# A change to a kernel

A Trainium2 kernel in raw Bass. Each change is traced through the code before it is run; then its result is given, and at the end why.

## The inputs

From the reference program:

~~~python
D_MODEL = 2048
BATCH = 1
SEQ = 512
DEPTH = 1
PLE_DIM = 256
D_CONV = D_MODEL // 2
CONV_K = 3
D_REC = D_MODEL // 2
HG_HEAD_DIM = 128
HG_HEADS = D_REC // HG_HEAD_DIM
HG_VDIM = D_REC // HG_HEADS
CHUNK = 64
EPS = 1e-6
LB_FLOOR = 1e-30
IN_SPLITS = [D_CONV, D_CONV, D_CONV, D_CONV,
             D_REC, D_REC, D_REC, D_REC,
             D_MODEL, D_MODEL]
IN_COLS = sum(IN_SPLITS)
ATTN_WIDTH = D_MODEL // 2
HEAD_DIM_ATTN = 128
N_HEADS_ATTN = ATTN_WIDTH // HEAD_DIM_ATTN
DILATION_PATTERNS = ((128, 1), (512, 4), (2048, 16))
RET_WIDTH = D_MODEL // 2
N_HEADS_RET = 4
RET_V_DIM = RET_WIDTH // N_HEADS_RET
RET_QK_DIM = RET_V_DIM // 2
RET_CHUNK = 128
MIX_WIDTH = ATTN_WIDTH + RET_WIDTH
IN_SPLIT_SIZES = (ATTN_WIDTH, ATTN_WIDTH, ATTN_WIDTH, ATTN_WIDTH,
                  N_HEADS_RET * RET_QK_DIM, N_HEADS_RET * RET_QK_DIM, RET_WIDTH, RET_WIDTH)
IN_PROJ_WIDTH = sum(IN_SPLIT_SIZES)
NORM_EPS = 1e-6
MASK_VALUE = -1e30
_drawn_inputs = setup_inputs
def setup_inputs(seed=0):
    out = dict(first_inputs(seed))
    for name, value in second_inputs(seed + 1).items():
        if name != "x":
            out[name + "_2"] = value
    return out
def setup_inputs(seed=0):
    import zlib
    import numpy as np
    out = dict(_drawn_inputs(seed))
    spreads = {}
    factors = {'norm_mix_g': 3.964,
     'hg_norm_g': 8.0,
     'ple_norm_g': 8.0,
     'final_norm_g': 2.703,
     'norm_gain_2': 8.0,
     'b_ada_2': 3.572,
     'final_gain_2': 2.844}
    for name, (base, spread) in spreads.items():
        noise = np.random.default_rng([zlib.crc32(name.encode()), seed]).standard_normal(out[name].shape)
        drawn = base * np.exp(spread * noise) if base else spread * noise
        out[name] = __import__('jax').numpy.asarray(drawn.astype(out[name].dtype))
    for name, factor in factors.items():
        out[name] = (out[name] * factor).astype(out[name].dtype)
    return out
~~~

## The kernel

This version passes the check below. Parts that the changes do not touch are left out, as marked.

~~~python
from collections import deque
import numpy as np
import concourse.bass as bass
from concourse import mybir
F32 = mybir.dt.float32
F32R = mybir.dt.float32r
F16 = mybir.dt.float16
U16 = mybir.dt.uint16
ALU = mybir.AluOpType
ACT = mybir.ActivationFunctionType
S = 512
D = 2048
# ... lines 13 to 18 left out
NRAW, NSPL = 4, 3
# ... lines 20 to 29 left out
class Signal:
    def __init__(self, nc, name, by=1):
        self.sem, self.by, self.n, self.at = nc.alloc_semaphore(name), by, 0, {}
    def step(self, *events):
        self.n += self.by
        for e in events:
            assert e not in self.at, e
            self.at[e] = self.n
        return self.by
class Engine:
    def __init__(self, e):
        self.e, self.met, self.table = e, {}, None
    def wait_ge(self, signal, value):
        if self.met.get(signal, 0) < value:
            self.e.wait_ge(signal.sem, value)
            self.met[signal] = value
# ... lines 46 to 79 left out
def idle(n):
    for _ in range(n):
        yield
class Turns:
    def __init__(self):
        self.chores, self.specials, self.pace, self.owed = deque(), deque(), 1.0, 0.0
# ... lines 86 to 99 left out
    def finish(self, queue):
        while queue:
            yield from self.piece(queue)
# ... lines 103 to 110 left out
def _plan():
    cg, bg, xa, za, q, fl, iv, og = [1024 * i for i in range(8)]
# ... lines 113 to 115 left out
    for half in range(2):
        for name, c in (("fl", fl), ("q", q), ("iv", iv), ("cg", cg), ("xa", xa), ("bg", bg), ("za", za)):
            add((name, half), "w_in", 0, 16, c + 512 * half)
    for half in range(2):
# ... lines 120 to 149 left out
LASTU = range(FIRST["out", 3], len(UNITS))
# ... lines 151 to 159 stand in the diff
    return min(n + AHEAD if n or k else 0, len(UNITS) - 1) + 1
def lo_upto(n, k):
    return hi_upto(n, k) if n < 2 else min(hi_upto(n, k), n + AHEAD + k % 2)
def load_upto(n, k):
    return min(lo_upto(n, k) + NRAW, len(UNITS))
def feed_upto(k, nk, ahead):
    return min((k if k < 2 else k - k % 2 + 1) + 1 + ahead, nk)
def build(nc, xT, pT, vec, logits, cst, masks, ident, w_in, w_a, w_b, w_o, w_gate, w_proj,
# ... lines 168 to 170 left out
    T, A, V, G, Y = (Engine(e) for e in (nc.tensor, nc.scalar, nc.vector, nc.gpsimd, nc.sync))
    base = 16512
    def sb(name, shape, dt, at):
        return nc.alloc_sbuf_tensor_at(name, [128] + shape, dt, offset=base + at)
# ... lines 175 to 177 left out
    XH = sb("XH", [16, 512], F32R, 40960)
    XL = sb("XL", [16, 512], F32R, 73728)
    C0 = 106496
# ... lines 181 to 185 left out
    VV = sb("V", [NVEC], F32, C0 + 3072)
# ... lines 187 to 189 left out
    W0 = C0 + 3680 + 4 * NVEC
# ... lines 191 to 194 left out
    def high_of(m):
# ... lines 196 to 220 stand in the diff
            return [(dense, ("unit", KEPT[0] - 1))]
        return [(dense, ("unit", m - NSPL))] * (m >= NSPL)
    def vcol(name, j):
        a, w = VEC[name]
        assert j < w
        return VV[:, a + j:a + j + 1]
# ... lines 227 to 229 left out
    bank = [nc.alloc_psum_tensor(f"bank{i}", [128, 512], F32) for i in range(8)]
    dense = Signal(nc, "dense_matmuls")
    side = Signal(nc, "side_matmuls")
    hi = Signal(nc, "weights_hi")
    lo = Signal(nc, "weights_lo")
    xhi = Signal(nc, "operand_hi")
    xlo = Signal(nc, "operand_lo")
    ev_a = Signal(nc, "bank_read_by_act")
    ev_d = Signal(nc, "bank_read_by_dve")
    act = Signal(nc, "act_work")
    dve = Signal(nc, "dve_work")
    pool = Signal(nc, "pool_work")
# ... lines 242 to 249 stand in the diff
    o_turned = Signal(nc, "heads_turned_by_sync", 16)
    o_turned2 = Signal(nc, "heads_turned_by_gpsimd", 16)
    spilled = Signal(nc, "x3_spilled", 16)
    ya_spilled = Signal(nc, "ya_spilled", 16)
# ... lines 254 to 259 left out
    banks = {}
# ... lines 261 to 269 left out
        banks[key] = b
# ... lines 271 to 275 left out
    def pe_dense(name, xh, xl, ready, swap=False, kmap=None, fed=False, cols=slice(0, 512)):
        nk = NK[name]
        mine = take(4, 0, NDENSE)
        banks[name] = mine
# ... lines 280 to 282 left out
        for k in range(nk):
# ... lines 284 to 291 left out
            for q, i, parts in work:
# ... lines 293 to 301 left out
                for j in parts:
# ... lines 303 to 312 left out
                    first, final = q == 0 and j == 0, q == nk - 1 and j == 2
# ... lines 314 to 322 left out
    def act_dense(name, feed=None, ahead=2):
        for k in range(NK[name]):
            n = FIRST[name] + k // 2
            while made["hi"] < hi_upto(n, k):
                m = made["hi"]
                made["hi"] += 1
                if m == 0:
                    yield from feed.upto(1)
                    A.wait_ge(ld["w0"], (yield ld["w0"], 0))
                    nc.scalar.copy(WH[:, 0, 0], RAW[:, 0, 0]).then_inc(hi.sem, hi.step("first"))
                    A.wait_ge(raw[0], (yield raw[0], 0))
                    nc.scalar.copy(WH[:, 0, 1], RAW[:, 0, 1]).then_inc(hi.sem, hi.step(0))
                    continue
                A.wait_ge(raw[m % NRAW], (yield raw[m % NRAW], m))
                for signal, event in split_free(m):
                    A.wait_ge(signal, (yield signal, event))
# ... lines 339 to 346 stand in the diff
                nc.scalar.copy(high_of(m), RAW[:, m % NRAW]).then_inc(hi.sem, hi.step(m))
# ... lines 348 to 352 left out
    def dve_dense(name, feed=None, ahead=2):
        for k in range(NK[name]):
            n = FIRST[name] + k // 2
            while made["lo"] < lo_upto(n, k):
                m = made["lo"]
                made["lo"] += 1
                if m == 0:
                    yield from feed.upto(1)
                    for k2, event in ((0, "first"), (1, 0)):
                        V.wait_ge(hi, (yield hi, event))
                        nc.vector.tensor_tensor(WL[:, 0, k2], RAW[:, 0, k2], WH[:, 0, k2].bitcast(F32), ALU.subtract
                                                ).then_inc(lo.sem, lo.step(event))
# ... lines 365 to 377 stand in the diff
                for signal, event in split_free(m):
                    V.wait_ge(signal, (yield signal, event))
                nc.vector.tensor_tensor(low_of(m), RAW[:, m % NRAW], high_of(m).bitcast(F32),
                                        ALU.subtract).then_inc(lo.sem, lo.step(m))
                if m + 1 in LASTU:
                    V.wait_ge(raw[(m + 1) % NRAW], (yield raw[(m + 1) % NRAW], m + 1))
# ... lines 384 to 430 left out
    def token_block(which, u):
        return {"11": (XH[:, u, FIRST_HALF], XL[:, u, FIRST_HALF]),
# ... lines 433 to 441 stand in the diff
        gone = [held[b] for b in mine]
        for i, b in enumerate(mine):
            held[b] = (ev_d if i else ev_a, (name, i))
        for u in range(8):
            n = FIRST[name] + u
            w = (n - SEVEN[0]) % 3
# ... lines 448 to 468 left out
    def gate_index(name):
        return name[1] + 4 * (name[0] == "gb")
    def quarter(out, half, tokens):
        return out[:, 2 * half:2 * half + 2, 256 * tokens:256 * tokens + 256]
    def seven_out_dve(name):
        out = OUT7[gate_index(name) % 2]
        product = {which: bank[banks[name][i]][:, :].rearrange("p (j t) -> p j t", j=2) for i, which in enumerate(PRODUCTS)}
# ... lines 476 to 502 stand in the diff
        if n < 2:
            A.wait_ge(o_spilled, (yield o_spilled, 0))
        else:
# ... lines 506 to 576 stand in the diff
            ins.then_inc(side.sem, side.step(event))
# ... lines 578 to 628 left out
    ST = sb("ST", [3, 128], F32, W0 + 89856)
# ... lines 630 to 635 stand in the diff
        A.wait_ge(ld["vec"], (yield ld["vec"], 0))
        for k in range(16):
            A.wait_ge(xload[k], (yield xload[k], 0))
            nc.scalar.activation(XH1[:, k], X0[:, k], ACT.Copy, scale=vcol("mix_g", k)
                                 ).then_inc(xhi.sem, xhi.step(("raw", k)))
# ... lines 641 to 660 left out
                op0=ALU.mult, op1=ALU.subtract).then_inc(xlo.sem, xlo.step(("raw", k)))
# ... lines 662 to 744 left out
    def forget_act(half):
        c0 = 4 * half
# ... lines 747 to 801 left out
        c0 = 4 * half
# ... lines 803 to 850 left out
        half = hh // 4
# ... lines 852 to 901 left out
            ins.then_inc(side.sem, side.step(("sums", hh)))
# ... lines 903 to 940 left out
        half = hh // 4
# ... lines 942 to 990 left out
    def hgrn_dve(i, hh):
        half = hh // 4
# ... lines 993 to 1026 left out
        def take_across(lev):
# ... lines 1028 to 1031 left out
            for odd in range(2):
                for p in range(2):
                    if lev == 6:
                        y, rows, cols, at = 64 * p + 32 * odd, slice(64 * p, 64 * p + 32), 64 * p + 32, 0
                    else:
                        y, rows, cols, at = 64 * odd + 32 * p, slice(32 * p, 32 * p + 32), 64, 64
                    src = b[y:y + 32, at:at + 2 * w].rearrange("p (c t) -> p c t", c=2)
                    dst = ATD[rows, odd::2, cols:cols + w]
# ... lines 1040 to 1153 left out
    def hgrn_sp(hh):
# ... lines 1155 to 1158 left out
        yield from turn_head(Y, nc.sync, hh, o_turned, BLOCKS[:8])
        yield
    YH = sb("YH", [8, 512], F32R, W0)
    YL = sb("YL", [8, 512], F32R, W0 + 16384)
# ... lines 1163 to 1173 stand in the diff
    def conv_dve(half):
        for i in range(4):
            j = 4 * half + i
            V.wait_ge(ev_d, (yield ev_d, (("xa", half), i)))
            nc.vector.tensor_scalar(YA[:, j], CGB[:, i, 0:512], vcol("conv", j), None, ALU.mult
# ... lines 1179 to 1185 left out
            nc.vector.scalar_tensor_tensor(out=YA[:, j], in0=CGB[:, i, 2:514], scalar=vcol("conv", 16 + j),
                                           in1=YA[:, j], op0=ALU.mult, op1=ALU.add
# ... lines 1188 to 1193 stand in the diff
            if i > 1:
                A.wait_ge(dve, (yield dve, ("silu", name, i - 2)))
# ... lines 1196 to 1218 stand in the diff
        for k in range(len(made_by)):
# ... lines 1220 to 1222 left out
            nc.scalar.copy(dst[:, k], src[:, k]).then_inc(xhi.sem, xhi.step((tag, k)))
            yield
    def split_dve(tag, dst, src, high, n):
        for k in range(n):
# ... lines 1227 to 1229 left out
            nc.vector.tensor_tensor(dst[:, k], src[:, k], high[:, k].bitcast(F32), ALU.subtract
                                    ).then_inc(xlo.sem, xlo.step((tag, k)))
# ... lines 1232 to 1234 left out
    GATES_GONE = [(dense, ("unit", SEVEN[-1]))] * 8
    O_GONE = [(dense, ("unit", FIRST["wb", 3] + j // 2)) for j in range(8)] + GATES_GONE
# ... lines 1237 to 1309 stand in the diff
        V.wait_ge(dve, (yield dve, ("ada", 191)))
# ... lines 1311 to 1322 left out
    AC = sb("AC", [2, 512], F32, W0 + 45056)
    GT = sb("GT", [4, 512], F32, W0 + 81920)
# ... lines 1325 to 1434 left out
    YY = sb("Y", [16, 512], F32, W0 + 32768)
# ... lines 1436 to 1636 left out
        half, j = h // 4, h % 4
# ... lines 1638 to 1654 left out
        half, j = h // 4, h % 4
# ... lines 1656 to 1858 left out
        turns = pe_turns
# ... lines 1860 to 1865 left out
        for half in range(2):
# ... lines 1867 to 1904 left out
        for half in range(2):
# ... lines 1906 to 1910 left out
        for half in range(2):
# ... lines 1912 to 1995 left out
    def act_program():
        turns = act_turns
# ... lines 1998 to 2002 left out
        for half in range(2):
# ... lines 2004 to 2028 left out
            for i in range(4):
                A.wait_ge(dense, (yield dense, (("cg", half), i)))
                A.wait_ge(dve, (yield dve, ("lf", half, 3)))
                nc.scalar.copy(CGB[:, i, 2:], bank[banks["cg", half][i]][:, :]
                               ).then_inc(ev_a.sem, ev_a.step((("cg", half), i)))
            yield from act_dense(("xa", half))
# ... lines 2035 to 2049 stand in the diff
                    turns.chores.append(idle(7))
# ... lines 2051 to 2058 stand in the diff
            yield from act_dense(("wa", g), None if g else ya_feed, 4)
        m_feed = Feed(split_act("m", XH, M, M_MADE, O_GONE))
        for g in range(4):
            if g == 3:
                turns.chores.append(rows_of(m_feed, 16))
            yield from act_dense(("wb", g))
        yield from m_feed.upto(8)
        for g in range(4):
# ... lines 2067 to 2072 stand in the diff
                    nc.scalar.copy(PH[:, k], PR[:, k]).then_inc(xhi.sem, xhi.step(("p", k)))
            for i in range(4):
                j = 4 * g + i
                A.wait_ge(ev_d, (yield ev_d, (("wo", g), i)))
                if j == 0:
                    dst = AC[:, 0]
                    A.wait_ge(xlo, (yield xlo, ("o", 7)))
                else:
                    dst = GT[:, i]
# ... lines 2082 to 2087 left out
        turns.pace = 1.0
# ... lines 2089 to 2112 left out
                                     ).then_inc(ev_a.sem, ev_a.step((("gate", g), i)))
# ... lines 2114 to 2146 left out
        for half in range(2):
# ... lines 2148 to 2157 left out
        for half in range(2):
# ... lines 2159 to 2252 left out
                             ).then_inc(act.sem, act.step("s3"))
# ... lines 2254 to 2327 left out
            nc.sync.dma_start(ov[:, k:k + n], XO[:, k:k + n]).then_inc(stored.sem, stored.step(("early", k)))
# ... lines 2329 to 2380 left out
    def dve_program():
        turns = dve_turns
# ... lines 2383 to 2389 left out
        for half in range(2):
# ... lines 2391 to 2422 left out
                                        ).then_inc(ev_d.sem, ev_d.step((("bg", half), i)))
# ... lines 2424 to 2438 stand in the diff
                    turns.chores.append(idle(7))
# ... lines 2440 to 2447 stand in the diff
            yield from dve_dense(("wa", g), None if g else ya_feed, 4)
            for i in range(4):
                V.wait_ge(dense, (yield dense, (("wa", g), i)))
                V.wait_ge(ld[f"sga{g}"], (yield ld[f"sga{g}"], 0))
                nc.vector.tensor_tensor(M[:, 4 * g + i], M[:, 4 * g + i], bank[banks["wa", g][i]][:, :], ALU.mult
                                        ).then_inc(ev_d.sem, ev_d.step((("wa", g), i)))
        m_feed = Feed(split_dve("m", XL, M, XH, 16))
        for g in range(4):
# ... lines 2456 to 2458 left out
            for i in range(4):
                j = 4 * g + i
                V.wait_ge(dense, (yield dense, (("wb", g), i)))
                V.wait_ge(ld["sgb"], (yield ld["sgb"], g))
# ... lines 2463 to 2465 left out
                V.wait_ge(ev_d, (yield ev_d, (("wa", g), i)))
                nc.vector.tensor_tensor(M[:, j], M[:, j], SG[:, i], ALU.add).then_inc(dve.sem, dve.step(("m", j)))
# ... lines 2468 to 2482 stand in the diff
        turns.pace = 1.0
# ... lines 2484 to 2526 left out
        for half in range(2):
# ... lines 2528 to 2532 left out
        for half in range(2):
# ... lines 2534 to 2576 left out
    def pool_program():
# ... lines 2578 to 2580 left out
        for hh in range(8):
            if hh:
                G.wait_ge(act, (yield act, ("low", hh - 1, 8)))
                nc.gpsimd.memset(RR[:, :], 0.0).then_inc(pool.sem, pool.step(("r", hh)))
                yield from turn_keys(G, nc.gpsimd, hh - 1, keys_turned2, BLOCKS[8:])
                yield from turn_head(G, nc.gpsimd, hh - 1, o_turned2, BLOCKS[8:])
            else:
# ... lines 2588 to 2595 stand in the diff
                G.wait_ge(pool, (yield pool, ("acc1", j - 1)))
            nc.gpsimd.tensor_tensor(AC[:, 0], AC[:, 0], GT[:, j % 4], ALU.add
                                    ).then_inc(pool.sem, pool.step(("acc1", j)))
        for j in range(1, 12):
            for u in range(2):
                G.wait_ge(act, (yield act, ("sq2u", u, j)))
# ... lines 2602 to 2609 left out
                            ).then_inc(ld["cst"].sem, ld["cst"].step("first"))
        nc.gpsimd.dma_start(CM[:, :, :], cst[:, 2 * TOEP:].rearrange("p (a b) -> p a b", a=3)
                            ).then_inc(ld["cst"].sem, ld["cst"].step(0))
# ... lines 2613 to 2625 left out
    def sp():
        turns = sp_turns
# ... lines 2628 to 2643 left out
        for half in range(2):
# ... lines 2645 to 2674 left out
        def reload_rest():
# ... lines 2676 to 2679 left out
            for n in (6, 7):
                Y.wait_ge(gates_spilled[n % 2], (yield gates_spilled[n % 2], n))
            nc.sync.dma_start(O[:, :, :], o_dram).then_inc(ld["o"].sem, ld["o"].step(0))
            yield from idle(4)
            Y.wait_ge(xlo, (yield xlo, ("ya", 7)))
# ... lines 2685 to 2690 stand in the diff
            yield
            Y.wait_ge(ev_d, (yield ev_d, (("wb", g - 1), 3)))
# ... lines 2693 to 2708 stand in the diff
            if g:
                turns.chores.append(next_gate(g))
            yield from sp_dense(("wb", g))
        yield from turns.finish(turns.chores)
        Y.wait_ge(dense, (yield dense, (("wb", 3), 3)))
# ... lines 2714 to 2729 left out
        turns.pace = 1.0
# ... lines 2731 to 2755 left out
                              ).then_inc(ld["gate"].sem, ld["gate"].step(j))
        nc.sync.dma_start(GN[:, :], fg2row.partition_broadcast(128)).then_inc(ld["gain"].sem, ld["gain"].step(0))
# ... lines 2758 to 2765 left out
def constants():
# ... lines 2767 to 2769 left out
    cst = np.concatenate([np.maximum(d, 0), np.maximum(-d, 0), d >= 0, d <= 0, count], 1).astype(np.float16)
# ... lines 2771 to 2775 left out
    return cst, np.concatenate(masks, 1).astype(np.uint16), np.eye(128, dtype=np.float32)
def kernel(**inputs):
# ... lines 2778 to 2786 left out
    cst, masks, ident = constants()
# ... lines 2788 to 2802 left out
    early, late = np.split(r.results[0]["out"], [384 * D])
    return np.concatenate([early.reshape(128, 16, 384).transpose(2, 1, 0).reshape(384, D), late.reshape(128, D)], 0)[None]
~~~

## The check

Each version is built for the chip and then run in the instruction-level simulator with its race detector on. The run must end, and the outputs must be finite and agree with the reference within bounds. A version can fail by a data race, a semaphore race, a deadlock, NaN or inf, wrong values, a read of memory that it has not written, or a refusal by the build. The simulator fills memory that was never written with NaN and refuses most reads of bytes that still belong to an earlier tile.

## Change 1, to the kernel above

~~~diff
--- before.py
+++ after.py
@@ -151,9 +151,10 @@
 KORDER = list(range(8, 16)) + list(range(8))
 SEVEN = range(FIRST["ga", 0], FIRST["wa", 0])
 PRODUCTS = ("11", "12", "s2", "s3", "s1", "s4", "22")
-SLOT = {"11": 0, "12": 1, "22": 2, "s1": 3, "s2": 4, "s3": 5, "s4": 6}
+SLOT = {"11": 0, "12": 1, "22": 2, "s3": 3, "s1": 4, "s2": 5, "s4": 6}
 FIRST_HALF, SECOND_HALF = slice(0, 256), slice(256, 512)
-ADA_EARLY, ADA_PACE = 96, 0.9
+NADA, ADA_PACE = 7, 1.6
+ADA_ZONES = (28, 98)
 def hi_upto(n, k):
     if n < 2:
         return k + 1
@@ -196,25 +197,27 @@
         return KEPT_H[:, m - KEPT[0]] if m in KEPT else WH[:, m % NSPL]
     def low_of(m):
         return KEPT_L[:, m - KEPT[0]] if m in KEPT else WL[:, m % NSPL]
-    WH7 = [sb(f"WH7_{u}", [7, 256], F32R, at) for u, at in enumerate((W0 + 24576, 16384, W0 + 80896))]
-    WL7 = [sb(f"WL7_{u}", [7, 256], F32R, at) for u, at in enumerate((W0 + 73728, 23552, W0 + 92160))]
+    WH7 = [sb(f"WH7_{u}", [7, 256], F32R, at) for u, at in enumerate((W0 + 24576, W0 + 80896, 16384))]
+    WL7 = [sb(f"WL7_{u}", [7, 256], F32R, at) for u, at in enumerate((W0 + 73728, W0 + 92160, 23552))]
     SUMS = [sb(f"SUMS{u}", [4, 256], F32, at) for u, at in enumerate((W0 + 88064, 30720))]
-    HF = [sb(f"HF{u}", [4, 256], F32, at) for u, at in enumerate((W0 + 80896, W0 + 24576))]
+    HF = [sb(f"HF{u}", [6, 256], F32, at) for u, at in enumerate((W0 + 81920, W0 + 24576))]
+    T2 = sb("T2", [8, 256], F32, W0 + 73728)
     TXH = sb("TXH", [3, 8, 256], F32R, W0)
     TXL = sb("TXL", [3, 8, 256], F32R, W0 + 49152)
     OUT7 = [sb(f"OUT7_{u}", [4, 512], F32, W0 + 32768 + 8192 * u) for u in range(2)]
+    def sums_of(m):
+        n = m - SEVEN[0]
+        return SUMS[0 if n < 2 else (n + 1) % 2]
     def raw_blocks(m):
         return RAW[:, m % NRAW].rearrange("p a (b c) -> p (a b) c", c=256)
     def split_free(m):
         if m in SEVEN:
             n = m - SEVEN[0]
-            if n == 1:
-                return [(dense, ("unit", SEVEN[0] - 1))]
-            if n < 3:
-                return [(xlo, ("t2", 7)), (dve, ("silu", ("og", 1), 3))] if n else [(xlo, ("t2", 7))]
-            return [(dense, ("unit", m - 3))]
+            if n < 2:
+                return [(xlo, ("t2", 7))]
+            return [(dense, ("unit", m - 3 if n > 2 else SEVEN[0] - 1))]
         if m - SEVEN[-1] in (1, 2, 3):
-            return [(dense, ("unit", SEVEN[-3])), (lo, SEVEN[-1]), (dve, ("ada", ADA_EARLY - 1))]
+            return [(dense, ("unit", SEVEN[-2])), (lo, SEVEN[-1])]
         if m in KEPT:
             return [(xlo, ("y", KORDER[-1])), (side, ("ao", 7))]
         if m in LASTU:
@@ -242,8 +245,8 @@
     raw = [Signal(nc, f"raw{i}", 16) for i in range(NRAW)]
     ld = {name: Signal(nc, f"load_{name}", 16) for name in
           ("vec", "log", "idn", "msk", "x0", "x1", "x2", "x4", "x7", "x11", "w0", "ya0", "ya1", "ya2", "ya3", "o", "sga0",
-           "sga1", "sga2", "sga3", "sgb", "early0", "early1", "xt0", "xt1", "xt2", "xt3", "p", "cst",
-           "ada0", "ada1", "ada2", "c", "x3_0", "x3_1", "x3_2", "x3_3", "gate", "gain")}
+           "sga1", "sga2", "sga3", "sgb", "xt0", "xt1", "xt2", "xt3", "p", "cst",
+           "ada0", "ada1", "ada2", "ada3", "ada4", "ada5", "ada6", "c0", "c1", "x3_0", "x3_1", "x3_2", "x3_3", "gate", "gain")}
     stored = Signal(nc, "out_stored", 16)
     keys_turned = Signal(nc, "keys_turned_by_sync", 16)
     keys_turned2 = Signal(nc, "keys_turned_by_gpsimd", 16)
@@ -339,8 +342,8 @@
                 if m in SEVEN:
                     u = (m - SEVEN[0]) % 3
                     nc.scalar.copy(WH7[u][:, 0:3], raw_blocks(m)[:, 0:3]).then_inc(hi.sem, hi.step(("plain", m)))
-                    A.wait_ge(pool, (yield pool, ("s4", m)))
-                    nc.scalar.copy(WH7[u][:, 3:7], SUMS[m % 2][:, :, :]).then_inc(hi.sem, hi.step(m))
+                    A.wait_ge(dve, (yield dve, ("s4", m)))
+                    nc.scalar.copy(WH7[u][:, 3:7], sums_of(m)[:, :, :]).then_inc(hi.sem, hi.step(m))
                     continue
                 if m in LASTU:
                     A.wait_ge(dve, (yield dve, ("gated_weights", m)))
@@ -365,13 +368,17 @@
                     continue
                 if m in SEVEN:
                     u = (m - SEVEN[0]) % 3
+                    if m - SEVEN[0] < 3:
+                        yield from weight_sums_dve(m)
+                    if m - SEVEN[0] > 1 and m + 1 in SEVEN:
+                        yield from weight_sums_dve(m + 1)
                     V.wait_ge(hi, (yield hi, ("plain", m)))
                     for signal, event in split_free(m):
                         V.wait_ge(signal, (yield signal, event))
                     nc.vector.tensor_tensor(WL7[u][:, 0:3], raw_blocks(m)[:, 0:3], WH7[u][:, 0:3].bitcast(F32),
                                             ALU.subtract).then_inc(lo.sem, lo.step(("plain", m)))
                     V.wait_ge(hi, (yield hi, m))
-                    nc.vector.tensor_tensor(WL7[u][:, 3:7], SUMS[m % 2][:, :, :], WH7[u][:, 3:7].bitcast(F32),
+                    nc.vector.tensor_tensor(WL7[u][:, 3:7], sums_of(m)[:, :, :], WH7[u][:, 3:7].bitcast(F32),
                                             ALU.subtract).then_inc(lo.sem, lo.step(m))
                     continue
                 V.wait_ge(hi, (yield hi, m))
@@ -433,9 +440,9 @@
                 "12": (XH[:, u + 8, FIRST_HALF], XL[:, u + 8, FIRST_HALF]),
                 "s4": (XH[:, u + 8, SECOND_HALF], XL[:, u + 8, SECOND_HALF]),
                 "s2": (XH[:, u, SECOND_HALF], XL[:, u, SECOND_HALF]),
-                "s1": (TXH[:, 0, u], TXL[:, 0, u]),
-                "s3": (TXH[:, 1, u], TXL[:, 1, u]),
-                "22": (TXH[:, 2, u], TXL[:, 2, u])}[which]
+                "22": (TXH[:, 0, u], TXL[:, 0, u]),
+                "s1": (TXH[:, 1, u], TXL[:, 1, u]),
+                "s3": (TXH[:, 2, u], TXL[:, 2, u])}[which]
     def seven_pe(name):
         mine = take(7, 0, 8)
         banks[name] = mine
@@ -476,27 +483,25 @@
         at = {which: (name, i) for i, which in enumerate(PRODUCTS)}
         V.wait_ge(ev_a, (yield ev_a, at["11"]))
         V.wait_ge(dense, (yield dense, at["s2"]))
-        nc.vector.tensor_tensor(quarter(out, 1, 0), quarter(out, 0, 0), product["s2"], ALU.add
+        nc.vector.tensor_tensor(quarter(out, 1, 0), product["s2"], quarter(out, 0, 0), ALU.subtract
                                 ).then_inc(ev_d.sem, ev_d.step(at["s2"]))
         nc.vector.tensor_tensor(quarter(out, 0, 0), quarter(out, 0, 0), product["12"], ALU.add
                                 ).then_inc(ev_d.sem, ev_d.step(at["12"]))
-        V.wait_ge(dense, (yield dense, at["s3"]))
+        V.wait_ge(dense, (yield dense, at["s1"]))
         V.wait_ge(ev_d, (yield ev_d, at["s2"]))
-        nc.vector.tensor_tensor(quarter(out, 1, 1), quarter(out, 1, 0), product["s3"], ALU.add
-                                ).then_inc(ev_d.sem, ev_d.step(at["s3"]))
-        V.wait_ge(dense, (yield dense, at["s1"]))
         nc.vector.tensor_tensor(quarter(out, 0, 1), quarter(out, 1, 0), product["s1"], ALU.add
                                 ).then_inc(ev_d.sem, ev_d.step((name, "u4")))
+        nc.vector.tensor_tensor(quarter(out, 1, 0), quarter(out, 1, 0), product["s3"], ALU.subtract
+                                ).then_inc(ev_d.sem, ev_d.step(at["s3"]))
+        V.wait_ge(ev_d, (yield ev_d, at["s3"]))
+        nc.vector.tensor_tensor(quarter(out, 1, 1), quarter(out, 1, 0), product["s1"], ALU.add
+                                ).then_inc(ev_d.sem, ev_d.step(at["s1"]))
         V.wait_ge(dense, (yield dense, at["s4"]))
-        V.wait_ge(ev_d, (yield ev_d, (name, "u4")))
-        nc.vector.tensor_tensor(quarter(out, 0, 1), quarter(out, 0, 1), product["s4"], ALU.add
+        nc.vector.tensor_tensor(quarter(out, 0, 1), product["s4"], quarter(out, 0, 1), ALU.subtract
                                 ).then_inc(ev_d.sem, ev_d.step(at["s4"]))
         V.wait_ge(dense, (yield dense, at["22"]))
-        nc.vector.tensor_tensor(quarter(out, 1, 0), quarter(out, 1, 1), product["22"], ALU.add
+        nc.vector.tensor_tensor(quarter(out, 1, 0), quarter(out, 1, 0), product["22"], ALU.subtract
                                 ).then_inc(ev_d.sem, ev_d.step(at["22"]))
-        V.wait_ge(ev_d, (yield ev_d, at["22"]))
-        nc.vector.tensor_tensor(quarter(out, 1, 1), quarter(out, 1, 1), product["s1"], ALU.add
-                                ).then_inc(ev_d.sem, ev_d.step(at["s1"]))
     def seven_out_act(name):
         out, n = OUT7[gate_index(name) % 2], gate_index(name)
         A.wait_ge(dense, (yield dense, (name, 0)))
@@ -506,71 +511,96 @@
             A.wait_ge(gates_spilled[n % 2], (yield gates_spilled[n % 2], n - 2))
         nc.scalar.copy(quarter(out, 0, 0), bank[banks[name][0]][:, :].rearrange("p (j t) -> p j t", j=2)
                        ).then_inc(ev_a.sem, ev_a.step((name, 0)))
-        for half, last in enumerate(("s4", "s1")):
+    def seven_gate_act(name):
+        out, n = OUT7[gate_index(name) % 2], gate_index(name)
+        yield
+        for half, last in enumerate(("s4", "22")):
             A.wait_ge(ev_d, (yield ev_d, (name, PRODUCTS.index(last))))
             A.use(SIG)
             nc.scalar.activation(out[:, 2 * half:2 * half + 2], out[:, 2 * half:2 * half + 2], ACT.Sigmoid
                                  ).then_inc(act.sem, act.step(("gate", n, half)))
+            yield
         A.wait_ge(act, (yield act, ("gate", n, 1)))
         nc.scalar.dma_start(gates_dram[:, 4 * n:4 * n + 4], out[:, :, :]
                             ).then_inc(gates_spilled[n % 2].sem, gates_spilled[n % 2].step(n))
     def token_sums_dve():
+        yield from idle(7)
         V.wait_ge(dve, (yield dve, ("o", 7)))
         V.wait_ge(o_turned, (yield o_turned, 7))
         V.wait_ge(o_turned2, (yield o_turned2, 7))
-        V.wait_ge(ya_spilled, (yield ya_spilled, 0))
-        for u in range(10):
+        def split(k):
+            if k == 0:
+                V.wait_ge(ya_spilled, (yield ya_spilled, 0))
+            V.wait_ge(xhi, (yield xhi, ("t", k)))
+            nc.vector.tensor_tensor(TXL[:, :, k], HF[k % 2][:, 3:6], TXH[:, :, k].bitcast(F32), ALU.subtract
+                                    ).then_inc(xlo.sem, xlo.step(("t", k)))
+        def split_second(k):
+            V.wait_ge(xhi, (yield xhi, ("t2", k)))
+            nc.vector.tensor_tensor(XL[:, k, SECOND_HALF], T2[:, k], XH[:, k, SECOND_HALF].bitcast(F32),
+                                    ALU.subtract).then_inc(xlo.sem, xlo.step(("t2", k)))
+        for u in range(8):
+            t = HF[u % 2]
             if u > 1:
-                k = u - 2
-                V.wait_ge(xhi, (yield xhi, ("t", k)))
-                nc.vector.tensor_tensor(TXL[:, :, k], HF[k % 2][:, 0:3], TXH[:, :, k].bitcast(F32), ALU.subtract
-                                        ).then_inc(xlo.sem, xlo.step(("t", k)))
-                V.wait_ge(xhi, (yield xhi, ("t2", k)))
-                nc.vector.tensor_tensor(XL[:, k, SECOND_HALF], HF[k % 2][:, 3], XH[:, k, SECOND_HALF].bitcast(F32),
-                                        ALU.subtract).then_inc(xlo.sem, xlo.step(("t2", k)))
-            if u < 8:
-                if u > 1:
-                    V.wait_ge(xlo, (yield xlo, ("t2", u - 2)))
-                nc.vector.tensor_tensor(HF[u % 2][:, :, :].rearrange("p (a b) c -> p a (b c)", a=2),
-                                        XH[:, u:u + 9:8].bitcast(F32), XL[:, u:u + 9:8].bitcast(F32), ALU.add
-                                        ).then_inc(dve.sem, dve.step(("rows", u)))
-            yield
+                V.wait_ge(xlo, (yield xlo, ("t", u - 2)))
+            nc.vector.tensor_tensor(t[:, 0:4].rearrange("p (a b) c -> p a (b c)", a=2),
+                                    XH[:, u:u + 9:8].bitcast(F32), XL[:, u:u + 9:8].bitcast(F32), ALU.add
+                                    ).then_inc(dve.sem, dve.step(("rows", u)))
+            yield
+            V.wait_ge(dve, (yield dve, ("rows", u)))
+            nc.vector.tensor_tensor(t[:, 4:6], t[:, 1:4:2], t[:, 0:2], ALU.subtract
+                                    ).then_inc(dve.sem, dve.step(("t1", u)))
+            V.wait_ge(dve, (yield dve, ("t1", u)))
+            nc.vector.tensor_tensor(T2[:, u], t[:, 3], t[:, 4], ALU.subtract).then_inc(dve.sem, dve.step(("t2", u)))
+            V.wait_ge(dve, (yield dve, ("t2", u)))
+            nc.vector.tensor_tensor(t[:, 3], T2[:, u], t[:, 2], ALU.subtract).then_inc(dve.sem, dve.step(("t4", u)))
+            if u < 4:
+                yield
+            if u:
+                yield from split(u - 1)
+            if u == 4:
+                yield from split_second(0)
+            if u > 4:
+                yield from split_second(2 * u - 9)
+                yield from split_second(2 * u - 8)
+            yield
+        yield from split(7)
+        yield from split_second(7)
     def token_sums_act():
+        yield from idle(7)
         A.wait_ge(dve, (yield dve, ("o", 7)))
-        yield
-        for k in range(8):
-            A.wait_ge(pool, (yield pool, ("t2", k)))
-            A.wait_ge(pool, (yield pool, ("t4", k)))
-            nc.scalar.copy(TXH[:, :, k], HF[k % 2][:, 0:3]).then_inc(xhi.sem, xhi.step(("t", k)))
+        def split_second(k):
             A.wait_ge(dense, (yield dense, ("unit", FIRST["og", 1] + k // 2)))
-            nc.scalar.copy(XH[:, k, SECOND_HALF], HF[k % 2][:, 3]).then_inc(xhi.sem, xhi.step(("t2", k)))
-            yield
-    def token_sums_pool():
-        for k in range(8):
-            t = HF[k % 2]
-            G.wait_ge(dve, (yield dve, ("rows", k)))
-            nc.gpsimd.tensor_tensor(t[:, 0], t[:, 1], t[:, 0], ALU.subtract).then_inc(pool.sem, pool.step(("t1", k)))
-            G.wait_ge(pool, (yield pool, ("t1", k)))
-            nc.gpsimd.tensor_tensor(t[:, 1], t[:, 3], t[:, 1], ALU.subtract).then_inc(pool.sem, pool.step(("t3", k)))
-            G.wait_ge(pool, (yield pool, ("t3", k)))
-            nc.gpsimd.tensor_tensor(t[:, 3], t[:, 3], t[:, 0], ALU.subtract).then_inc(pool.sem, pool.step(("t2", k)))
-            G.wait_ge(pool, (yield pool, ("t2", k)))
-            nc.gpsimd.tensor_tensor(t[:, 2], t[:, 2], t[:, 3], ALU.subtract).then_inc(pool.sem, pool.step(("t4", k)))
-    def weight_sums_pool():
-        for m in SEVEN:
-            a11, a12, a22, a21 = (raw_blocks(m)[:, i] for i in range(4))
-            s1, s2, s3, s4 = (SUMS[m % 2][:, i] for i in range(4))
-            G.wait_ge(raw[m % NRAW], (yield raw[m % NRAW], m))
-            if m - SEVEN[0] > 1:
-                G.wait_ge(lo, (yield lo, m - 2))
-            elif m % 2:
-                G.wait_ge(dense, (yield dense, ("unit", SEVEN[0] - 1)))
-            nc.gpsimd.tensor_tensor(s1, a21, a22, ALU.add).then_inc(pool.sem, pool.step(("s1", m)))
-            nc.gpsimd.tensor_tensor(s3, a11, a21, ALU.subtract).then_inc(pool.sem, pool.step(("s3", m)))
-            G.wait_ge(pool, (yield pool, ("s1", m)))
-            nc.gpsimd.tensor_tensor(s2, s1, a11, ALU.subtract).then_inc(pool.sem, pool.step(("s2", m)))
-            G.wait_ge(pool, (yield pool, ("s2", m)))
-            nc.gpsimd.tensor_tensor(s4, a12, s2, ALU.subtract).then_inc(pool.sem, pool.step(("s4", m)))
+            nc.scalar.copy(XH[:, k, SECOND_HALF], T2[:, k]).then_inc(xhi.sem, xhi.step(("t2", k)))
+        for u in range(8):
+            yield
+            if u < 4:
+                yield
+            A.wait_ge(dve, (yield dve, ("t4", u)))
+            nc.scalar.copy(TXH[:, :, u], HF[u % 2][:, 3:6]).then_inc(xhi.sem, xhi.step(("t", u)))
+            if u == 4:
+                yield from split_second(0)
+            if u > 4:
+                yield from split_second(2 * u - 9)
+                yield from split_second(2 * u - 8)
+            yield
+        yield from split_second(7)
+    def weight_sums_dve(m):
+        blocks, sums = raw_blocks(m), sums_of(m)
+        V.wait_ge(raw[m % NRAW], (yield raw[m % NRAW], m))
+        if m - SEVEN[0] == 2:
+            V.wait_ge(dense, (yield dense, ("unit", SEVEN[0] - 1)))
+        elif m - SEVEN[0] in (0, 1):
+            V.wait_ge(xlo, (yield xlo, ("t", 7)))
+            if m != SEVEN[0]:
+                V.wait_ge(lo, (yield lo, m - 1))
+        else:
+            V.wait_ge(lo, (yield lo, m - 2))
+        nc.vector.tensor_tensor(sums[:, 0:2], blocks[:, 0:3:2], blocks[:, 3:4].broadcast_to([128, 2, 256]), ALU.add
+                                ).then_inc(dve.sem, dve.step(("s13", m)))
+        V.wait_ge(dve, (yield dve, ("s13", m)))
+        nc.vector.tensor_tensor(sums[:, 2], sums[:, 1], blocks[:, 0], ALU.add).then_inc(dve.sem, dve.step(("s2", m)))
+        V.wait_ge(dve, (yield dve, ("s2", m)))
+        nc.vector.tensor_tensor(sums[:, 3], blocks[:, 1], sums[:, 2], ALU.add).then_inc(dve.sem, dve.step(("s4", m)))
     def ones_sum(out, src, event=None, start=True, stop=True):
         ins = nc.tensor.matmul(out[:, :], ONES, src, start=start, stop=stop)
         if event:
@@ -630,6 +660,7 @@
     ZK = sb("ZK", [12, 32], F32, W0 + 89856)
     KEYS = sb("KEYS", [512], F32, W0 + 91392)
     TMP = sb("TMP", [2, 512], F32, W0 + 94464)
+    TMP_LAST = [sb(f"TMP_LAST{u}", [512], F32, at) for u, at in enumerate((C0 + 1024, W0 + 99328))]
     ATD = AT[:, :].rearrange("p (c x) -> p c x", x=128)
     CH = [slice(128 * c, 128 * c + 128) for c in range(4)]
     def feed_raw_act():
@@ -1163,11 +1194,10 @@
     M = sb("M", [16, 512], F32, W0 + 49152)
     SG = sb("SG", [4, 512], F32, W0 + 81920)
     AST = sb("AST", [3, 512], F32, W0 + 90112)
+    ASX = [sb(f"ASX{u}", [4, 512], F32, W0 + at) for u, at in enumerate((81920, 32768, 24576))]
     CB = sb("CB", [2, 512], F32, W0 + 96256)
     PART = sb("PART", [192], F32, W0 + 100352)
     SGT = sb("SGT", [512], F32, C0 + 1024)
-    ASTE = sb("ASTE", [2, 512], F32, 34816)
-    CBE = sb("CBE", [512], F32, 38912)
     ya_dram = nc.dram_tensor("ya_dram", [128, 8, 512], F32, kind="Internal").ap()
     o_dram = nc.dram_tensor("o_dram", [128, 8, 512], F32, kind="Internal").ap()
     gates_dram = nc.dram_tensor("gates_dram", [128, 32, 512], F32, kind="Internal").ap()
@@ -1188,6 +1218,8 @@
                                            ).then_inc(dve.sem, dve.step(("conv", j)))
             yield
             yield
+    def silu_tmp(name, i):
+        return TMP_LAST[i % 2][:, :] if name == ("og", 1) else TMP[:, i % 2]
     def silu_act(name, tmp):
         for i in range(4):
             A.wait_ge(dense, (yield dense, (name, i)))
@@ -1196,23 +1228,24 @@
             elif name in tmp:
                 A.wait_ge(dve, (yield dve, ("silu", tmp[name], i + 2)))
             A.use(SIG)
-            nc.scalar.activation(TMP[:, i % 2], bank[banks[name][i]][:, :], ACT.Sigmoid
+            nc.scalar.activation(silu_tmp(name, i), bank[banks[name][i]][:, :], ACT.Sigmoid
                                  ).then_inc(act.sem, act.step(("silu", name, i)))
     def silu_dve(name, dst, ready=()):
         for i in range(4):
             V.wait_ge(act, (yield act, ("silu", name, i)))
-            nc.vector.tensor_tensor(TMP[:, i % 2], TMP[:, i % 2], bank[banks[name][i]][:, :], ALU.mult
+            tmp = silu_tmp(name, i)
+            nc.vector.tensor_tensor(tmp, tmp, bank[banks[name][i]][:, :], ALU.mult
                                     ).then_inc(ev_d.sem, ev_d.step((name, i)))
             V.wait_ge(ev_d, (yield ev_d, (name, i)))
             if name[0] == "og":
                 j = 4 * name[1] + i
                 V.wait_ge(o_turned, (yield o_turned, j))
                 V.wait_ge(o_turned2, (yield o_turned2, j))
-                nc.vector.scalar_tensor_tensor(out=dst[i], in0=dst[i], scalar=vcol("hg_g", j), in1=TMP[:, i % 2],
+                nc.vector.scalar_tensor_tensor(out=dst[i], in0=dst[i], scalar=vcol("hg_g", j), in1=tmp,
                                                op0=ALU.mult, op1=ALU.mult).then_inc(dve.sem, dve.step(("silu", name, i)))
             else:
                 V.wait_ge(ready[i][0], (yield ready[i]))
-                nc.vector.tensor_tensor(dst[i], dst[i], TMP[:, i % 2], ALU.mult
+                nc.vector.tensor_tensor(dst[i], dst[i], tmp, ALU.mult
                                         ).then_inc(dve.sem, dve.step(("silu", name, i)))
     SILU_BEFORE = {("za", 1): ("za", 0), ("og", 0): ("za", 1), ("og", 1): ("og", 0)}
     def split_act(tag, dst, src, made_by, gone=None):
@@ -1237,73 +1270,57 @@
     M_MADE = [(dve, ("m", j)) for j in range(16)]
     def load_c(q):
         nc.sync.dma_start(c_row(q), crow[:, 512 * q:512 * q + 512].partition_broadcast(128)
-                          ).then_inc(ld["c"].sem, ld["c"].step(q))
+                          ).then_inc(ld[f"c{q % 2}"].sem, ld[f"c{q % 2}"].step(q))
     def c_row(q):
-        return CBE[:, :] if 48 * q < ADA_EARLY else CB[:, q % 2]
+        return CB[:, q % 2]
     def ada_row(n):
-        return ASTE[:, n % 2] if n < ADA_EARLY else AST[:, n % 3]
+        u = n % NADA
+        return AST[:, u] if u < 3 else ASX[sum(n >= z for z in ADA_ZONES)][:, u - 3]
     def ada_loaded(n):
-        return ld[f"early{n % 2}"] if n < ADA_EARLY else ld[f"ada{n % 3}"]
+        return ld[f"ada{n % NADA}"]
     def load_ada(n):
+        if n >= NADA:
+            Y.wait_ge(dve, (yield dve, ("ada", n - NADA)))
+        if n >= ADA_ZONES[0]:
+            Y.wait_ge(xlo, (yield xlo, ("o", 7)))
+        if n >= ADA_ZONES[1]:
+            Y.wait_ge(dense, (yield dense, (("wa", 3), 3)))
         nc.sync.dma_start(ada_row(n), w_ada[n]).then_inc(ada_loaded(n).sem, ada_loaded(n).step(n))
-    def early_ada_sp():
-        Y.wait_ge(dense, (yield dense, ("unit", SEVEN[0] - 1)))
+    def ada_sp():
+        Y.wait_ge(dense, (yield dense, ("unit", SEVEN[-1])))
         load_c(0)
-        for n in range(2):
-            load_ada(n)
-        yield
-        for n in range(ADA_EARLY):
-            Y.wait_ge(dve, (yield dve, ("ada", n)))
-            if n + 2 < ADA_EARLY:
-                load_ada(n + 2)
-            if n == 47:
-                load_c(1)
-            yield
-    def late_ada_sp():
-        Y.wait_ge(dense, (yield dense, ("unit", SEVEN[-1])))
-        load_c(2)
-        for n in range(ADA_EARLY, ADA_EARLY + 3):
-            load_ada(n)
-        yield
-        for n in range(ADA_EARLY, 192):
-            if n + 3 < 192:
-                Y.wait_ge(dve, (yield dve, ("ada", n)))
-                load_ada(n + 3)
-            if n == ADA_EARLY + 8:
-                load_c(3)
+        for n in range(NADA):
+            yield from load_ada(n)
+        load_c(1)
+        yield
+        for n in range(NADA, 192):
+            yield from load_ada(n)
+            if n in (48 + NADA, 96 + NADA):
+                load_c(n // 48 + 1)
             yield
     def c_act(q):
-        A.wait_ge(ld["c"], (yield ld["c"], q))
+        A.wait_ge(ld[f"c{q % 2}"], (yield ld[f"c{q % 2}"], q))
         if q:
             A.wait_ge(dve, (yield dve, ("c", q - 1)))
         else:
             A.wait_ge(dve, (yield dve, ("silu", ("og", 1), 3)))
         A.use(SIG)
         nc.scalar.activation(SGT[:, :], c_row(q), ACT.Sigmoid).then_inc(act.sem, act.step(("c", q)))
-    def ada_act(first, last):
-        yield from c_act(first // 48)
-        yield
-        for n in range(first, last):
-            if n == 48:
-                yield from c_act(1)
-            if n == 120:
-                yield from c_act(3)
+    def ada_act():
+        for n in range(192):
+            if n in (0, 4, 70, 118):
+                yield from c_act((n + 46) // 48)
             yield
     def c_dve(q):
         V.wait_ge(act, (yield act, ("c", q)))
         nc.vector.tensor_tensor(c_row(q), c_row(q), SGT[:, :], ALU.mult).then_inc(dve.sem, dve.step(("c", q)))
-    def ada_dve(first, last):
-        yield from c_dve(first // 48)
-        yield
-        for n in range(first, last):
-            q = n // 48
-            if n == 48:
-                yield from c_dve(1)
-            if n == 128:
-                yield from c_dve(3)
+    def ada_dve():
+        for n in range(192):
+            if n in (0, 20, 80, 130):
+                yield from c_dve((n + 40) // 48)
             V.wait_ge(ada_loaded(n), (yield ada_loaded(n), n))
-            V.wait_ge(dve, (yield dve, ("c", q)))
-            nc.vector.tensor_tensor_reduce(ada_row(n), ada_row(n), c_row(q), 1.0, 0.0, ALU.mult, ALU.add,
+            V.wait_ge(dve, (yield dve, ("c", n // 48)))
+            nc.vector.tensor_tensor_reduce(ada_row(n), ada_row(n), c_row(n // 48), 1.0, 0.0, ALU.mult, ALU.add,
                                            PART[:, n:n + 1]).then_inc(dve.sem, dve.step(("ada", n)))
             yield
     def modulation_dve():
@@ -2035,15 +2052,13 @@
             yield from act_dense(("bg", half))
             yield from act_dense(("za", half))
             yield from silu_act(("za", half), SILU_BEFORE)
+        turns.chores.append(token_sums_act())
         yield from act_dense(("og", 0))
         yield from silu_act(("og", 0), SILU_BEFORE)
-        turns.specials.append(token_sums_act())
         yield from act_dense(("og", 1))
         yield from turns.finish(turns.specials)
         yield from silu_act(("og", 1), SILU_BEFORE)
         ya_feed = Feed(split_act("ya", YH, YA, YA_MADE))
-        turns.specials.append(ada_act(0, ADA_EARLY))
-        turns.pace = ADA_PACE
         for name in ("ga", "gb"):
             for g in range(4):
                 if name == "gb" and g == 3:
@@ -2051,8 +2066,9 @@
                     turns.chores.append(rows_of(ya_feed, 2))
                 yield from act_dense((name, g))
                 yield from seven_out_act((name, g))
-        yield from turns.finish(turns.specials)
-        turns.specials.append(ada_act(ADA_EARLY, 192))
+                turns.specials.append(seven_gate_act((name, g)))
+        turns.specials.append(ada_act())
+        turns.pace = ADA_PACE
         for g in range(4):
             if g == 1:
                 turns.chores.append(rows_of(Feed(split_act("o", XH, O, O_MADE, GATES_GONE)), 8))
@@ -2067,6 +2083,7 @@
             yield from act_dense(("wo", g), None if g else m_feed)
             if g == 0:
                 A.wait_ge(ld["p"], (yield ld["p"], 0))
+                A.wait_ge(dve, (yield dve, ("ada", ADA_ZONES[1] - 1)))
                 A.wait_ge(xlo, (yield xlo, ("o", 7)))
                 A.wait_ge(dense, (yield dense, (("wb", 3), 3)))
                 for k in range(2):
@@ -2424,15 +2441,13 @@
             yield from dve_dense(("za", half))
             yield from silu_dve(("za", half), [YA[:, 4 * half + i] for i in range(4)],
                                 [(ev_d, (("bg", half), i)) for i in range(4)])
+        turns.chores.append(token_sums_dve())
         yield from dve_dense(("og", 0))
         yield from silu_dve(("og", 0), [O[:, i] for i in range(4)])
-        turns.specials.append(token_sums_dve())
         yield from dve_dense(("og", 1))
         yield from turns.finish(turns.specials)
         yield from silu_dve(("og", 1), [O[:, 4 + i] for i in range(4)])
         ya_feed = Feed(split_dve("ya", YL, YA, YH, 8))
-        turns.specials.append(ada_dve(0, ADA_EARLY))
-        turns.pace = ADA_PACE
         for name in ("ga", "gb"):
             for g in range(4):
                 if name == "gb" and g == 3:
@@ -2440,8 +2455,8 @@
                     turns.chores.append(rows_of(ya_feed, 2))
                 yield from dve_dense((name, g))
                 yield from seven_out_dve((name, g))
-        yield from turns.finish(turns.specials)
-        turns.specials.append(ada_dve(ADA_EARLY, 192))
+        turns.specials.append(ada_dve())
+        turns.pace = ADA_PACE
         for g in range(4):
             if g == 1:
                 turns.chores.append(rows_of(Feed(split_dve("o", XL, O, XH, 8)), 8))
@@ -2468,15 +2483,20 @@
         yield from m_feed.upto(8)
         for g in range(4):
             yield from dve_dense(("wo", g), None if g else m_feed)
+            if g == 3:
+                yield from turns.finish(turns.specials)
             if g == 0:
                 for k in range(2):
                     V.wait_ge(xhi, (yield xhi, ("p", k)))
+                    V.wait_ge(dve, (yield dve, ("ada", ADA_ZONES[1] - 1)))
                     nc.vector.tensor_tensor(PL[:, k], PR[:, k], PH[:, k].bitcast(F32), ALU.subtract
                                             ).then_inc(xlo.sem, xlo.step(("p", k)))
             for i in range(4):
                 j = 4 * g + i
                 V.wait_ge(dense, (yield dense, (("wo", g), i)))
                 V.wait_ge(ld[f"xt{g}"], (yield ld[f"xt{g}"], 0))
+                if g == 3:
+                    V.wait_ge(dve, (yield dve, ("ada", 191)))
                 nc.vector.tensor_tensor(X1[:, j], XT[:, j], bank[banks["wo", g][i]][:, :], ALU.add
                                         ).then_inc(ev_d.sem, ev_d.step((("wo", g), i)))
         yield from turns.finish(turns.specials)
@@ -2588,8 +2608,6 @@
                 nc.gpsimd.memset(RR[:, :], 0.0).then_inc(pool.sem, pool.step(("r", hh)))
         yield from turn_keys(G, nc.gpsimd, 7, keys_turned2, BLOCKS[8:])
         yield from turn_head(G, nc.gpsimd, 7, o_turned2, BLOCKS[8:])
-        yield from token_sums_pool()
-        yield from weight_sums_pool()
         for j in range(1, 16):
             G.wait_ge(act, (yield act, ("sq1", j)))
             if j > 1:
@@ -2685,6 +2703,7 @@
             for g in range(1, 4):
                 load_gate(ld[f"sga{g}"], 0, M[:, 4 * g:4 * g + 4], g)
                 yield from idle(4)
+            Y.wait_ge(dve, (yield dve, ("ada", ADA_ZONES[0] - 1)))
             load_gate(ld["sgb"], 0, SG[:, :, :], 4)
             yield
         def next_gate(g):
@@ -2693,16 +2712,14 @@
             load_gate(ld["sgb"], g, SG[:, :, :], 4 + g)
             yield
         turns.chores.append(spill_heads())
-        turns.specials.append(early_ada_sp())
-        turns.pace = ADA_PACE
         for name in ("ga", "gb"):
             for g in range(4):
                 if name == "gb" and g == 3:
                     turns.chores.append(reload_ya())
                     turns.chores.append(reload_rest())
                 yield from sp_dense((name, g))
-        yield from turns.finish(turns.specials)
-        turns.specials.append(late_ada_sp())
+        turns.specials.append(ada_sp())
+        turns.pace = ADA_PACE
         for g in range(4):
             yield from sp_dense(("wa", g))
         for g in range(4):
~~~

### Trace

1. The hunks, in order.
- Constants: `SLOT` renumbered; `ADA_EARLY` replaced by `NADA, ADA_PACE = 7, 1.6` and `ADA_ZONES = (28, 98)`.
- Buffers: `WH7`/`WL7` slots 1 and 2 swapped, `HF` grown to 6 blocks, new `T2`, `sums_of`, new `split_free` waits.
- Semaphores: `early0`, `early1`, `c` go; `ada3..ada6`, `c0`, `c1` come.
- `act_dense`/`dve_dense`: weight sums wait on `dve`; DVE makes them.
- `token_block`: "22", "s1", "s3" take `TXH` rows 0, 1, 2.
- `seven_out_dve`: new signs and order; the gate sigmoid moves into `seven_gate_act`.
- Token and weight sums leave Pool for DVE.
- `TMP_LAST`, `silu_tmp` and `ASX` added; `ASTE`, `CBE` removed.
- One ada stream of 192 rows over 7 slots.
- Programs: token sums become chores; waits on `("ada", 27)`, `("ada", 97)` and `("ada", 191)` added.

2. Weight algebra. `sums[:, 0:2]` adds block 3 to blocks 0 and 2: s3=a11+a21, s1=a22+a21. Then s2=s1+a11 and s4=a12+s2. Slots 3, 4, 5, 6 receive s3, s1, s2, s4, as `SLOT` says. The old signs were s2=s1-a11, s3=a11-a21, s4=a12-s2. Are the new ones wrong? Negating a11 and a12 in the old scheme gives exactly the new sums, with s3 and s4 negated, so the outputs must carry those signs.

3. Token algebra. `HF` rows 0..3 are b11, b12, b21, b22. `t[:, 4:6] = t[:, 1:4:2] - t[:, 0:2]` gives b12-b11 and b22-b12, which are t1 and t3. `T2` is b22-t1. `t[:, 3] = T2 - t[:, 2]` is t2-b21, the old t4 negated. `HF[:, 3:6]` is (-t4, t1, t3), matching rows "22", "s1", "s3".

4. Outputs. q10 = s2 product - p11 = U2; q00 = p11+p12 = C11; q01 = U2+p(s1); q10 = U2-p(s3) = U3; q11 = U3+p(s1) = C22; q01 = p(s4)-U4 = C12; q10 = U3-p(22) = C21. All four are right.
The step at `s3` comes after `u4`, so `V.wait_ge(ev_d, ... at["s3"])` also covers q01 before the s4 line. Bank s1 is released only at its second reader. The dense wait for s1 (index 4) covers s3 (index 3). Each subtraction has only one PSUM input, and the Trainium skill's PSUM page allows at most one.

5. Gate sigmoid. Half 0 needs 12 and s4, and s4 is stepped later. Half 1 needs s1 and 22, and 22 is last. The spill follows half 1. `seven_out_act` for gate n waits for spill n-2, queued a whole group earlier, and each generator takes only a few pieces.

6. Bytes from W0: `TXH` 0..24576, `HF1` 24576..30720, `TXL` 49152..73728, `T2` 73728..81920, `HF0` 81920..88064, `SUMS0` 88064..92160, `WL7_1` 92160..99328. `T2` touches neither `TXL` nor `HF0`. `WH7_0` overlays `HF1`, `WL7_0` overlays `T2`, and `WH7_1` overlays `HF0` and the end of `T2`. Units n<2 wait for `("t2", 7)`, the last step of `token_sums_dve`, after DVE has waited for ACT's reads. Closed.
`T2` is written before the `ya_spilled` wait; the place of `YA` is left out, so an overlap is not shown.

7. `WL7_1` covers `TMP` (94464..98560) and no longer waits for `("silu", ("og", 1), 3)`. Is `TMP` live? `silu_tmp` sends `("og", 1)` to `TMP_LAST`, and silu of `("og", 0)` precedes the og,1 dense loop on DVE. Closed. `TMP_LAST1` ends at W0+101376, 256 bytes past `PART`. With base 16512 and W0=110176+4*NVEC, the end is 228064+4*NVEC against 229376. NVEC is left out, so no total can be formed.

8. `SUMS` reuse. n=0 and n=1 use `SUMS0`, and n=1 waits for `lo` of n=0. n=2 uses `SUMS1` after `("unit", SEVEN[0] - 1)`. At n=2 the sums of n=3 go to `SUMS0`, waiting for `lo` of n=1. A middle trip, n=30, writes the sums of 31 into slot 0 after `lo` of 29. At n=63, `m + 1 in SEVEN` is false. Every unit gets its sums once.

9. After the block: unit 62 has u=2, the one in the ordinary weight area, and `split_free` waits for `SEVEN[-2]`. `SUMS1` was last read for unit 62, covered by `(lo, SEVEN[-1])`.

10. Token timing. The layout of pieces per k is left out; one chore piece per k is assumed. ACT idles 7, copies t0 at piece 10, t3 at 19, t4 with second(0) at 21. og,0 takes 16 pieces, so second(0) falls in og,1 at k=4 and its dense unit (k=0,1) needs no later ACT work. Piece 23 asks for units 0 and 1 of og,1, piece 27 for units 2 and 3, piece 28 for unit 3. DVE keeps the same beat. A copy of k has k<=u, so `T2[:, k]` exists. `rows(u)` waits for `("t", u-2)`, which frees its `HF` slot. Whether `("o", 7)` is already emitted at piece 8 depends on left-out lines.

11. Ada rows. Slot n%7 is reused after `("ada", n - 7)`. Zone 0 is `SG`, and `sgb` waits for row 27. Zone 1 is the first half of `O`, after `("o", 7)` is split. Zone 2 is W0+24576, the second half of `YL`, after `(("wa", 3), 3)`. AST, CB and zone 0 begin after `SEVEN[-1]`. `PH`/`PL` wait for row 97, and the last quarter of `X1` for row 191.

12. c rows. ACT takes q=0,1,2,3 at n=0,4,70,118; DVE at 0,20,80,130, each before 48q. `load_c(2)` comes at n=55, after row 48 is consumed, and `load_c(3)` at n=103, after row 96. Each CB half is free. `SGT` is rewritten only after `("c", q - 1)`.

13. Could SP block itself? Its chore waits for row 27, which its own special loads at piece 22, about k=14 at pace 1.6. The chore first waits for gate spill 7, which ACT now emits after gb,3, then idles 4 and three times 4. That puts it near k=16 of wa or later, provided it reaches the spill wait around the start of wa. DVE handles row 27 near k=18, within SP's prefetch of several units. Row 28's wait for `("o", 7)` falls near k=14, and that chore ends near k=16, also within prefetch. Exact counts rest on left-out lines.

14. Pace. 128 k at 1.6 give about 204 pieces for 192 rows, and DVE finishes its specials before waiting for row 191.

15. Nothing printed fails. The main remaining risk is a circular wait from the tuned chores (steps 10 and 13), then hidden overlaps. The riskiest new access is `WL7_1` over `TMP`, closed by `silu_tmp` and the `("t2", 7)` wait. The forecast is a pass.

Verdict before the run: it passes the check (chance of passing: 75 in 100).

### Result

The version passed the check. It also gave the right result on a Trainium2 chip.

## Why change 1 passed

A near version failed with a semaphore race:

~~~text
SemaphoreRace: Activation (I-12400) waits for semaphore $149 load_c >= 16, which can be met by SP (I-12335) (incremented it to 16) and also by SP (I-12343) (incremented it to 32): on hardware the wait may pass after either.
~~~

From that version to this one:

~~~diff
--- before.py
+++ after.py
@@ -247,5 +247,5 @@
           ("vec", "log", "idn", "msk", "x0", "x1", "x2", "x4", "x7", "x11", "w0", "ya0", "ya1", "ya2", "ya3", "o", "sga0",
            "sga1", "sga2", "sga3", "sgb", "xt0", "xt1", "xt2", "xt3", "p", "cst",
-           "ada0", "ada1", "ada2", "ada3", "ada4", "ada5", "ada6", "c", "x3_0", "x3_1", "x3_2", "x3_3", "gate", "gain")}
+           "ada0", "ada1", "ada2", "ada3", "ada4", "ada5", "ada6", "c0", "c1", "x3_0", "x3_1", "x3_2", "x3_3", "gate", "gain")}
     stored = Signal(nc, "out_stored", 16)
     keys_turned = Signal(nc, "keys_turned_by_sync", 16)
@@ -1271,5 +1271,5 @@
     def load_c(q):
         nc.sync.dma_start(c_row(q), crow[:, 512 * q:512 * q + 512].partition_broadcast(128)
-                          ).then_inc(ld["c"].sem, ld["c"].step(q))
+                          ).then_inc(ld[f"c{q % 2}"].sem, ld[f"c{q % 2}"].step(q))
     def c_row(q):
         return CB[:, q % 2]
@@ -1300,5 +1300,5 @@
             yield
     def c_act(q):
-        A.wait_ge(ld["c"], (yield ld["c"], q))
+        A.wait_ge(ld[f"c{q % 2}"], (yield ld[f"c{q % 2}"], q))
         if q:
             A.wait_ge(dve, (yield dve, ("c", q - 1)))
~~~

The easiest place to break is the start of `ada_sp`. It issues `load_c(0)`, seven ada loads and `load_c(1)`, and no wait separates the two c loads. With one `ld["c"]`, both DMAs count on one semaphore. The message shows this: the Activation wait `load_c >= 16` can be met by either of two SP increments. The counts name them: each `step` adds 16, so the increment to 16 is `load_c(0)`, the one to 32 is `load_c(1)`, and the wait for 16 is that of `c_act(0)`.

The rule comes from the message, and the Trainium skill's DMA page agrees: two DMAs in flight on one semaphore can fill each other's count, so each in-flight slot that is waited for separately needs its own.

`ld[f"c{q % 2}"]`, used in both `load_c` and `c_act`, gives each `CB` half its semaphore. Reuse is ordered too. `load_c(2)` follows `load_ada(55)`, which waits for `("ada", 48)`. By then rows 0 to 47 have finished with half 0, and load 0 was waited for long before. `load_c(3)` follows the wait for `("ada", 96)`, after rows 48 to 95 have used half 1. The old code used one `ld["c"]` safely, because waits on ada rows stood between successive loads, for example `if n == 47:` before `load_c(1)`.

The trace in hindsight. The forecast was right. Step 12 came nearest: it recounts correctly (loads at 55 and 103, each `CB` half free) but tests only the memory, and no step asks whether both opening c loads could meet one wait. Step 1 merely lists `c0` and `c1`, and step 15 ranks circular waits and overlaps instead. Steps 2 to 4 close the signs soundly. Step 6 (place of `YA`), step 7 (`NVEC`), step 10 (pieces per k), step 11 (places of `O`, `PH`, `X1`) and step 13 (chore counts) rested on left-out lines or estimates. The pass settles the build's space, the deadlock and the overlap doubts for the simulated run. The chip result adds only a correct output.

To carry over. When a change prefetches a second DMA before the first has been waited for, check that each in-flight buffer that is waited for separately has its own semaphore, and that a reload on that semaphore is ordered after the earlier load's wait or its completion, and after the buffer's last reader.
